# Two-layer transformer block stack with Fourier, MLA and GQA branches

A Trainium2 kernel in Tile, and a series of changes to it. Each change is traced through the code, then its result is given.

The kernel runs two layers, each with Fourier, latent-attention and grouped-query branches, a gated merge, an output projection and a squared-ReLU MLP with adaptive layer norm. Most fp32 matmul operands are split into a rounded `hi` and a remainder `lo`, and `chain` accumulates up to three products per slice in PSUM, mostly in a bank of tag `one`. Weights arrive through `raw` tiles (3 slots) and are mostly split into `wh`/`wl` tiles (5 slots each) on ScalarE and VectorE. Row tiles are written as generators that `skew` advances one step per round, with a `fill` generator stepped after them from round `at` on. Tile derives the waits from the order in which the code reads and writes each tile, and gives slots back after a tile's last access.

## The inputs

The reference program's inputs, by name, type and shape:

~~~text
x: float32 [1, 512, 1024]
c: float32 [1, 1024]
ctx: float32 [1, 256, 1024]
c_ctx: float32 [1024]
w_ada: float32 [2, 1024, 6144]
b_ada: float32 [2, 6144]
w_in: float32 [2, 1024, 4896]
b_gate: float32 [2, 3072]
mla_q_g: float32 [2, 256]
mla_kv_g: float32 [2, 256]
w_uq: float32 [2, 256, 768]
w_uk: float32 [2, 256, 512]
w_uv: float32 [2, 256, 512]
gqa_q_g: float32 [2, 64]
gqa_k_g: float32 [2, 64]
w_fo: float32 [2, 512, 1024]
w_mo: float32 [2, 512, 1024]
w_go: float32 [2, 512, 1024]
w_o: float32 [2, 1024, 1024]
ln1_g: float32 [2, 1024]
ln1_b: float32 [2, 1024]
w1: float32 [2, 1024, 4096]
w2: float32 [2, 4096, 1024]
ln2_g: float32 [2, 1024]
ln2_b: float32 [2, 1024]
~~~

## The kernel

This version passes the check below. Parts that the changes do not touch are left out, as marked.

~~~python
import itertools
import math
from contextlib import ExitStack
import numpy as np
import concourse.bass as bass
import concourse.tile as tile
from concourse import mybir
F32 = mybir.dt.float32
F32R = mybir.dt.float32r
AF = mybir.ActivationFunctionType
ALU = mybir.AluOpType
AXX = mybir.AxisListType.X
AXY = mybir.AxisListType.XY
PSUM = bass.MemoryType.PSUM
DRAM = bass.MemoryType.DRAM
D = 1024
SEQ = 512
CTX = 256
DEPTH = 2
TALL = SEQ + CTX
DFF = 4 * D
EPS = 1e-6
ALPHA = (2.0 * DEPTH) ** 0.25
MLA_SCALE = 96 ** -0.5
OFF_CKV, OFF_KR, OFF_KG, OFF_VG = 0, 256, 288, 416
OFF_F, OFF_CQ, OFF_QG, OFF_GATE = 544, 1056, 1312, 1824
NGRP = 8
def shape_tables():
# ... lines 29 to 35 left out
    cols = np.tile(np.arange(64), SEQ // 64).astype(np.float32)
    def rope(d):
        n = d // 4
        fr = (np.float32(10000.0) ** (-np.arange(n, dtype=np.float32) / np.float32(n))).astype(np.float32)
        ang = np.concatenate([rows[:, None] * fr, cols[:, None] * fr], -1).astype(np.float32)
        return np.cos(ang.astype(np.float64)), np.sin(ang.astype(np.float64))
# ... lines 42 to 63 left out
    def dft(n, k):
        m = (np.arange(n)[:, None] * np.arange(k)[None, :]) % n
        a = 2.0 * np.pi * m / n
        return np.cos(a) / math.sqrt(n), np.sin(a) / math.sqrt(n)
# ... lines 68 to 74 left out
class Act:
    def __init__(self, *parts):
        self.parts = [p if isinstance(p, list) else [(0, p.shape[1], p)] for p in parts]
    def at(self, part, k, sl=slice(None)):
        for k0, k1, t in self.parts[part]:
            if k0 <= k < k1:
                return t[:, k - k0, sl]
    def cols(self, part, sl):
        return [(k0, k1, t[:, :, sl]) for k0, k1, t in self.parts[part]]
class Build:
    def __init__(self, tc, A):
        self.tc, self.nc, self.A = tc, tc.nc, A
        self.es = ExitStack()
        self.n = 0
        self.nsplit = 0
        self.om = {}
    def pool(self, es, name, bufs=1, space=None, side=None):
        kw = {}
        if space is not None:
            kw["space"] = space
        if side is not None:
            kw["side"] = side
        if space is not DRAM:
            kw["reuse_waits"] = "tile"
        return es.enter_context(self.tc.tile_pool(name=name, bufs=bufs, **kw))
    def t(self, pool, shape, tag, dt=F32, bufs=None):
        self.n += 1
        kw = {} if bufs is None else {"bufs": bufs}
        return pool.tile(list(shape), dt, tag=tag, name=f"{tag}_{self.n}", **kw)
    def raw(self, pieces, shape):
        r = self.t(self.wp, shape, "raw", bufs=3)
        for sl, v in pieces:
            self.nc.sync.dma_start(r[sl], v)
        return r
    def split(self, src, shape):
        nc = self.nc
        hi = self.t(self.wp, shape, "wh", F32R, bufs=self.NW)
        lo = self.t(self.wp, shape, "wl", F32R, bufs=self.NW)
        nc.scalar.copy(hi, src)
        nc.vector.tensor_sub(lo, src, hi.bitcast(F32))
        return hi, lo
    def split_to(self, hi, lo, src):
        self.nc.scalar.copy(hi, src)
        self.nc.vector.tensor_sub(lo, src, hi.bitcast(F32))
    def chain(self, out, terms):
        n = len(terms)
        for i, (l, r) in enumerate(terms):
            self.nc.tensor.matmul(out, l, r, start=(i == 0), stop=(i == n - 1))
    def bank(self):
        return self.t(self.ps, [128, 512], "one", bufs=4)
    def two(self):
        return self.t(self.ps, [128, 2, 512], "two", bufs=2)
    def w(self, name, l):
        return self.A[name][l].rearrange("(k p) n -> p k n", p=128)
    def unitsA(self, view, c0, nchunk, K=8):
        for g in range(0, nchunk, 2):
            us = [tuple(self.t(self.wp, [128, K, 128], x, F32R, bufs=self.NW) for x in ("wh", "wl")) for _ in range(2)]
            for q in range(2):
                ks = slice(q * K // 2, (q + 1) * K // 2)
                r = self.raw([(slice(None), view[:, ks, c0 + g * 128:c0 + (g + 2) * 128])], [128, K // 2, 256])
                for u in range(2):
                    self.split_to(us[u][0][:, ks], us[u][1][:, ks], r[:, :, u * 128:(u + 1) * 128])
            yield us[0]
            yield us[1]
    def ahead(self, view, c0, n):
        out = []
        for u in range(n):
            r = self.raw([(slice(None), view[:, :, c0 + u * 128:c0 + (u + 1) * 128])], [128, 8, 128])
            hi, lo = (self.t(self.wx, [128, 8, 128], x, F32R, bufs=self.NX) for x in ("xh", "xl"))
            self.split_to(hi, lo, r)
            out.append((hi, lo))
        return out
    def unitsB(self, view, k0, nk, colpieces):
        ncol = sum(b - a for a, b in colpieces)
        kper = min(1024 // ncol, nk)
        out = []
        for g in range(0, nk, kper):
            n = min(kper, nk - g)
            pieces = []
            c = 0
            for a, b in colpieces:
                pieces.append(((slice(None), slice(None), slice(c, c + b - a)), view[:, k0 + g:k0 + g + n, a:b]))
                c += b - a
            r = self.raw(pieces, [128, n, ncol])
            hi, lo = self.split(r, [128, n, ncol])
            out += [(hi[:, k], lo[:, k]) for k in range(n)]
        return out
    def termsA(self, unit, act, sl=slice(None), K=8):
        hi, lo = unit
        ts = []
        for k in range(K):
            ts += [(hi[:, k, :], act.at(0, k, sl)), (hi[:, k, :], act.at(1, k, sl)), (lo[:, k, :], act.at(0, k, sl))]
        return ts
    def termsB(self, lh, units, cols=slice(None)):
        ts = []
        for k, (hi, lo) in enumerate(units):
            a, b = lh(k)
            ts += [(a, hi[:, cols]), (a, lo[:, cols]), (b, hi[:, cols])]
        return ts
    def rstd(self, ms, n):
        nc = self.nc
        nc.gpsimd.tensor_scalar_add(ms, ms, EPS)
        nc.gpsimd.tensor_tensor(ms, ms, self.mhalf[:, :n], op=ALU.pow)
    def half_stats(self, x, st, i):
        self.nc.vector.bn_stats(st[:, i], x[:, i * 512:(i + 1) * 512])
    def ln_stats(self, x, st=None):
        nc = self.nc
        known = st is not None
        if not known:
            st = self.t(self.sm, [128, 2, 6], "st", bufs=2)
        mv = self.t(self.sm, [128, 2], "mv", bufs=3)
        rs = self.t(self.sm, [128, 1], "rs", bufs=3)
        for i in range(known, 2):
            self.half_stats(x, st, i)
        nc.vector.bn_aggr(mv, st)
        nc.vector.tensor_scalar_add(rs, mv[:, 1:2], EPS)
        nc.gpsimd.tensor_tensor(rs, rs, self.mhalf[:, 0:1], op=ALU.pow)
        return mv[:, 0:1], rs
    def neg_mean(self, mu, rs):
        nb = self.t(self.sm, [128, 1], "nb", bufs=2)
        self.nc.vector.scalar_tensor_tensor(nb, mu, -1.0, rs, op0=ALU.mult, op1=ALU.mult)
        return nb
    def modulate(self, x, pool, cols, act, sl, quick):
        nc = self.nc
        mu, rs = self.ln_stats(x)
        nb = self.neg_mean(mu, rs)
        yield
        xn = self.t(pool, [128, D], "xn", bufs=2)
        nc.scalar.activation(xn, x, AF.Identity, bias=nb, scale=rs)
        yield
        ps = self.two()
        for j in range(8):
            nc.tensor.transpose(ps[:, j // 4, (j % 4) * 128:(j % 4 + 1) * 128], xn[:, j * 128:(j + 1) * 128], self.ident)
        h = self.t(pool, [128, 8, 128], "h", bufs=2)
        for j in range(8):
            src = ps[:, j // 4, (j % 4) * 128:(j % 4 + 1) * 128]
            if quick and j % 2:
                nc.vector.tensor_scalar(h[:, j], src, cols[:, 0, j:j + 1], cols[:, 1, j:j + 1], op0=ALU.mult, op1=ALU.add)
            else:
                nc.scalar.activation(h[:, j], src, AF.Identity, bias=cols[:, 1, j:j + 1], scale=cols[:, 0, j:j + 1])
        yield
        for (k0, k1, hi), (_, _, lo) in zip(act.cols(0, sl), act.cols(1, sl)):
            if quick and k1 - k0 == 8:
                for a in (0, 4):
                    nc.scalar.copy(hi[:, a:a + 4], h[:, a:a + 4])
                    nc.vector.tensor_sub(lo[:, a:a + 4], h[:, a:a + 4], hi[:, a:a + 4].bitcast(F32))
            else:
                nc.scalar.copy(hi, h[:, k0:k1])
                (nc.vector if quick else nc.gpsimd).tensor_tensor(lo, h[:, k0:k1], hi.bitcast(F32), op=ALU.subtract)
    def skew(self, n, start, newest=False, fill=iter(()), at=0):
        live = []
        i = r = 0
        while i < n or live:
            if i < n:
                live.append(start(i))
                i += 1
            for g in live[::-1] if newest else list(live):
                if next(g, self) is self:
                    live.remove(g)
            if r >= at:
                next(fill, None)
            r += 1
    def silu(self):
        nc, A = self.nc, self.A
        cc = self.t(self.sm, [128, 2, 8], "cc", bufs=1)
        nc.sync.dma_start(cc[:, 0, :], A["c"][0].rearrange("(k p) -> p k", p=128))
        nc.scalar.dma_start(cc[:, 1, :], A["c_ctx"].rearrange("(k p) -> p k", p=128))
        th = self.t(self.sm, [128, 2, 8], "th", bufs=1)
# ... lines 243 to 247 left out
    def mod_start(self, pool):
# ... lines 249 to 283 left out
        for s in range(2):
            dst = self.mc[0][0][s]
            nc.vector.tensor_add(dst[:, 1, :], cols[:, s, 0:8], bc[:, 0:8])
            nc.vector.scalar_tensor_tensor(dst[:, 0, :], cols[:, s, 8:16], 1.0, bc[:, 8:16], op0=ALU.add, op1=ALU.add)
    def mod_chunk(self, l, q, streams, pool):
        nc, A = self.nc, self.A
        view = self.w("w_ada", l)
        acc = [self.t(pool, [128, 512], f"macc{s}", bufs=1) for s in range(streams)]
        for g in range(4):
            r = self.raw([(slice(None), view[:, 2 * g:2 * g + 2, q * 512:(q + 1) * 512])], [128, 2, 512])
            for k in range(2):
                for s in range(streams):
                    sc = self.s[:, s, 2 * g + k:2 * g + k + 1]
                    if g == 0 and k == 0:
                        nc.vector.tensor_scalar_mul(acc[s], r[:, k, :], sc)
                    else:
                        nc.vector.scalar_tensor_tensor(acc[s], r[:, k, :], sc, acc[s], op0=ALU.mult, op1=ALU.add)
            yield
        hl = [self.split(acc[s], [128, 512]) for s in range(streams)]
        b = self.raw([(slice(None), A["b_ada"][l, q * 512:(q + 1) * 512].unsqueeze(0))], [1, 512])
        yield
        for s in range(streams):
            ps = self.bank()
            self.chain(ps[:1, :], [(self.one[:, 0:1], x) for x in hl[s]])
            r = acc[s][0:1, :]
            nc.vector.tensor_add(r, ps[:1, :], b)
            nc.sync.dma_start(self.mods[l][s][q * 512:(q + 1) * 512].unsqueeze(0), r)
        yield
    def mod_chunks(self, l, qs, pool):
        for q, streams in qs:
            yield from self.mod_chunk(l, q, streams, pool)
    def load_cols(self, l, sub, s):
        nc = self.nc
        o = 3 * sub * D
        dst = self.mc[l][sub][s]
        m = self.mods[l][s]
        nc.sync.dma_start(dst[:, 1, :], m[o:o + D].rearrange("(k p) -> p k", p=128))
        nc.sync.dma_start(dst[:, 0, :], m[o + D:o + 2 * D].rearrange("(k p) -> p k", p=128))
        nc.vector.tensor_scalar_add(dst[:, 0, :], dst[:, 0, :], 1.0)
    def cfg(self, l):
        self.l = l
        if l == 0:
            self.T, self.NB, self.NH, self.NT = TALL, 384, 2, 6
        else:
            self.T, self.NB, self.NH, self.NT = SEQ, 512, 1, 4
        self.TPH = self.NB // 128
    def block(self, shape, dt=F32R, small=False):
        return self.t(self.hbB if small else self.hbA, shape, "hbB" if small else "hbA", dt)
    def where(self, i):
        h, o = divmod(i, self.TPH)
        return h, slice(o * 128, (o + 1) * 128)
    def halves(self):
        return [(h, slice(h * self.NB, (h + 1) * self.NB)) for h in range(self.NH)]
    def tile_list(self):
        return list(range(self.NT)) + ([4, 5] if self.l else [])
    def xrow(self, l, i):
        if l == 0:
            return self.A["x"][0, i * 128:(i + 1) * 128, :] if i < 4 else self.A["ctx"][0, (i - 4) * 128:(i - 3) * 128, :]
        return self.xs[i]
    def fourier(self, l, hT, units, pre):
        nc, A = self.nc, self.A
        T, NT = self.T, self.NT
        with ExitStack() as es:
# ... lines 347 to 351 left out
            def tables():
# ... lines 353 to 358 left out
                if l == 0:
                    r = self.raw([(slice(None), A["dft_c"])], [128, 2, 2, 256])
                    self.split_to(cc[:, 0], cc[:, 1], r)
            def group(g):
                unit = next(units)
                u = self.t(fp, [128, 2, T], "u", F32R, bufs=2)
# ... lines 365 to 383 left out
                for v, p in ((1, pb), (0, pa)):
                    ts = []
                    for i in range(4):
                        x = [ab[:, q, i, v * 128:(v + 1) * 128] for q in range(2)]
                        ts += [(x[0], cs[:, 0, v, i, :]), (x[0], cs[:, 1, v, i, :]), (x[1], cs[:, 0, v, i, :])]
                    self.chain(p[:, :258], ts)
                sb = self.t(fp, [128, 258], "sb", bufs=2)
                nc.scalar.copy(sb, pb[:, :258])
# ... lines 392 to 394 left out
                if l == 0:
                    p = self.bank()
                    ts = []
                    for i in range(2):
                        for v in range(2):
                            x = [ab[:, q, 4 + i, v * 128:(v + 1) * 128] for q in range(2)]
                            ts += [(x[0], cc[:, 0, v, i, :]), (x[0], cc[:, 1, v, i, :]), (x[1], cc[:, 0, v, i, :])]
                    self.chain(p[:, :256], ts)
                    nc.scalar.copy(f[:, 512:768], p[:, :256])
                nc.sync.dma_start(self.oT[l][0][g], f)
            self.skew(4, group, newest=True)
    def small_proj(self, l, hT, es_mla, es_gqa):
        nc, A = self.nc, self.A
        T, NT = self.T, self.NT
        mp = self.pool(es_mla, f"mla{l}", side="right")
        gp = self.pool(es_gqa, f"gqa{l}", side="right")
        ckvT = self.t(mp, [128, 2, 2, TALL], "ckvT", F32R)
        cqT = self.t(mp, [128, 2, 2, T], "cqT", F32R)
        kr4 = self.t(mp, [128, 2, TALL], "kr4", F32R)
        KH = self.t(gp, [128, 2, 2, TALL], "KH", F32R)
        VG = self.t(gp, [128, 6, 2, 2, 64], "VG", F32R)
        QG = [self.block([128, 8, 384] if l == 0 else [128, 4, 512], small=True) for _ in range(2)]
        self.qgv = (lambda h, i: QG[i // 3][:, h, (i % 3) * 128:(i % 3 + 1) * 128]) if l == 0 else (lambda h, i: QG[h // 4][:, h % 4, i * 128:(i + 1) * 128])
        view = self.w("w_in", l)
        with ExitStack() as es:
            tp = self.pool(es, f"sp{l}")
            def rope_tables(nm, scale):
# ... lines 422 to 438 left out
            def norm(src, ms):
                n = self.t(tp, [128, 256], "cn", bufs=2)
                nc.scalar.activation(n, src, AF.Identity, bias=0.0, scale=ms)
                return n
# ... lines 443 to 451 left out
            def sumsq(ms, src):
                junk = self.t(tp, [128, 256], "qb", bufs=1)
                n = src.shape[-1]
                nc.scalar.activation(junk[:, :n], src, AF.Square, scale=1.0 / math.sqrt(n), accum_out=ms)
            def rope(pool_tag, kn, nh, cos, sin, i, bufs):
                a = self.t(tp, [128, nh, 64], pool_tag + "a", bufs=bufs)
                b = self.t(tp, [128, nh, 64], pool_tag + "b", bufs=bufs)
                bc = lambda t, x, y: t[:, i, x:y].unsqueeze(1).to_broadcast([128, nh, y - x])
                nc.gpsimd.tensor_tensor(a, kn, bc(cos, 0, 64), op=ALU.mult)
                nc.vector.tensor_tensor(b[:, :, 0:32], kn[:, :, 32:64], bc(sin, 0, 32), op=ALU.mult)
                nc.vector.tensor_tensor(b[:, :, 32:64], kn[:, :, 0:32], bc(sin, 32, 64), op=ALU.mult)
                return a, b
            def proj(units, i, n):
                h, ts = self.where(i)
                act = hT[h] if i < NT else self.hTc
                if i >= NT:
                    ts = slice((i - NT) * 128, (i - NT + 1) * 128)
                ps = self.bank()
                self.chain(ps[:, :n], self.termsB(lambda k: (act.at(0, k, ts), act.at(1, k, ts)), units, slice(0, n)))
                return ps
            def ckv(units, tab, i):
                ps = proj(units, i, 256)
                ms = self.t(self.sm, [128, 1], "msc", bufs=2)
                sumsq(ms, ps[:, 0:256])
                self.rstd(ms, 1)
                n = norm(ps[:, 0:256], ms)
                return lambda: normT(n, kvg, ckvT, i)
            def kgvg(units, tab, i):
                ps = proj(units, i, 256)
                ms = self.t(self.sm, [128, 2], "ms", bufs=2)
# ... lines 482 to 492 left out
                def post():
                    s = slice(i * 128, (i + 1) * 128)
                    p = self.bank()
                    for h in range(2):
                        nc.tensor.transpose(p[:, h * 128:(h + 1) * 128], kk[:, h], self.ident)
                    self.split_to(KH[:, :, 0, s], KH[:, :, 1, s], p[:, 0:256].rearrange("p (h t) -> p h t", h=2))
                return post
            def krcq(units, tab, i):
                isq = i < NT
                ps = proj(units, i, 288 if isq else 32)
# ... lines 503 to 518 left out
                def post():
                    s = slice(i * 128, (i + 1) * 128)
                    p = self.bank()
                    nc.tensor.transpose(p[:, 0:128], kr.rearrange("p a b -> p (a b)"), self.ident)
                    self.split_to(kr4[:, 0, s], kr4[:, 1, s], p[:, 0:128])
                    if isq:
                        normT(n, qg, cqT, i)
                return post
            def queries(g):
                def f(units, tab, i):
                    ps = proj(units, i, 256)
                    psv = ps[:, :256].rearrange("p (h d) -> p h d", h=4)
# ... lines 531 to 570 left out
        self.ckvT, self.cqT, self.kr4, self.KH, self.VG, self.QG = ckvT, cqT, kr4, KH, VG, QG
    def gates(self, l, hT, tp):
        nc, A = self.nc, self.A
        bg = self.t(tp, [128, 24], "bg")
# ... lines 575 to 577 left out
        def order():
            late = []
            for j, unit in enumerate(self.unitsA(self.w("w_in", l), OFF_GATE, 24)):
                for h, sl in self.halves():
                    if j >= 24 - self.LATE and h == self.NH - 1:
                        late.append((j, unit, h, sl))
                    else:
                        yield j, unit, h, sl
            yield from late
# ... lines 587 to 596 left out
    def interleave(self, a, na, b, nb):
        done = 0
        for i in range(na):
            next(a, None)
            while done * na < (i + 1) * nb:
                next(b, None)
                done += 1
        for _ in a:
            pass
# ... lines 606 to 609 left out
        def lat(i):
            ps = self.two()
            for th in range(2):
                sl = slice(th * 384, (th + 1) * 384)
                self.chain(ps[:, th, :384], list(zip(qf(i), kf(sl))))
            nm = self.t(self.sm, [128, 1], "nm", bufs=3)
            nc.vector.tensor_reduce(nm, ps[:, :, :384], axis=AXY, op=ALU.max, negate=True)
            nc.scalar.activation(hd["ex"][:, i, :].rearrange("p (a b) -> p a b", a=2), ps[:, :, :384], AF.Exp, bias=nm, scale=1.0, accum_out=rs[:, i, col:col + 1])
# ... lines 618 to 627 left out
    def value_steps(self, hd):
# ... lines 629 to 631 left out
        def tr(tt):
            pt = self.bank()
            for i in range(4):
                nc.tensor.transpose(pt[:, i * 128:(i + 1) * 128], hd["ex"][:, i, tt * 128:(tt + 1) * 128], self.ident)
            self.nsplit += 1
            p = st[tt] = self.t(self.wp, [128, 2, 512], "wh" if self.nsplit % 2 else "wl", F32R, bufs=self.NW)
            self.split_to(p[:, 0], p[:, 1], pt)
# ... lines 639 to 647 left out
        def out(po, sl, n):
            ot = self.t(self.ap, [64, 512], "ot", bufs=2)
            nc.scalar.copy(ot[:, :n], po[64:128, :n])
            nc.vector.tensor_add(dst[:, sl], po[0:64, :n], ot[:, :n])
        def pv(tt):
            if tt == 0:
                st["po"] = self.bank()
            po = st["po"]
            nc.tensor.matmul(po, vf(tt), st[tt][:, 0], start=(tt == 0), stop=False)
            nc.tensor.matmul(po, vf(tt), st[tt][:, 1], start=False, stop=(tt == 5))
            if tt == 5:
                out(po, slice(0, 512), 512)
        def pvc():
            po = self.bank()
            ts = []
            for tt in range(2):
                for q in range(2):
                    ts.append((vf(4 + tt), st["c"][:, q, tt * 256:(tt + 1) * 256]))
            self.chain(po[:, :256], ts)
            out(po, slice(512, 768), 256)
        T = [lambda t=t: tr(t) for t in range(6)]
        V = [lambda t=t: pv(t) for t in range(6)]
# ... lines 670 to 673 left out
    def branch_out(self, l, pool, b):
        nc = self.nc
        NB = self.NB
        view = self.w("w_go" if b else "w_fo", l)
        def rows(sl):
            o = self.t(pool, [128, 4, 2, NB], "bo", F32R)
            for c in range(0, 4, 2):
                r = self.raw([((slice(None), e), self.oT[l][b][c + e][:, sl]) for e in range(2)], [128, 2, NB])
                self.split_to(o[:, c:c + 2, 0], o[:, c:c + 2, 1], r)
            return o
        def weights(j):
            r = self.raw([(slice(None), view[:, :, j * 128:(j + 1) * 128])], [128, 4, 128])
            self.nsplit += 1
            w = self.t(self.wp, [128, 2, 4, 128], "wh" if self.nsplit % 2 else "wl", F32R, bufs=self.NW)
            nc.scalar.copy(w[:, 0], r)
            nc.gpsimd.tensor_tensor(w[:, 1], r, w[:, 0].bitcast(F32), op=ALU.subtract)
            return w
# ... lines 691 to 714 left out
        store()
    def paced(self, gen, num, den):
        n = 0
        while True:
            n += num
            while n >= den:
                n -= den
                next(gen, None)
            yield
    def run_heads(self, heads, fill, then=None):
# ... lines 725 to 728 left out
        for n in range(len(heads) + 1):
            hd = heads[n] if n < len(heads) else None
            nx = heads[n + 1] if n + 1 < len(heads) else None
            S = (hd.get("scores") or self.score_steps(hd)) if hd else []
            T, V = self.value_steps(prev) if prev else ([], [])
            T, V, S = T[::-1], V[::-1], S[::-1]
# ... lines 735 to 753 left out
    def normalise(self, l, branch, grp, rs, pairs):
        nc = self.nc
        NT, T = self.NT, self.T
# ... lines 757 to 778 left out
    def gqa_heads(self, l):
        NT = self.NT
# ... lines 781 to 784 left out
                def qf(i, h=h):
                    q = self.qgv(h, i)
                    return [q, q]
                def kf(sl, grp=grp):
                    return [self.KH[:, grp, 0, sl], self.KH[:, grp, 1, sl]]
                def vf(tt, grp=grp):
                    return self.VG[:, tt, grp].rearrange("p a b -> p (a b)")
# ... lines 792 to 798 left out
            def __missing__(hd, key):
                if g % 2 == 0:
                    st["pairs"][g // 2] = self.t(self.ap, [128, self.T], "op", bufs=3)
                return st["pairs"][g // 2][(g % 2) * 64:(g % 2 + 1) * 64, :]
        fin = (lambda: self.normalise(l, branch, grp, st["rs"], st["pairs"])) if g == 3 else None
        return Head(prep=prep, qf=qf, kf=kf, vf=vf, rs=st["rs"], col=g, fin=fin)
    def mla_weights(self, l):
# ... lines 806 to 810 left out
        ws = {}
        def weights(p):
            raw = self.t(self.wp, [128, 2, 3, 128], "raw", bufs=3)
            nc.sync.dma_start(raw[:, :, 2], wk[:, :, p * 128:(p + 1) * 128])
            for e in range(2):
                no, ro = (0, 64) if e == 0 else (64, 0)
                for d0, s0, n in ((no, 0, 64), (ro, 64, 32), (ro + 32, 80, 16), (ro + 48, 64, 16)):
                    nc.sync.dma_start(raw[:, :, e, d0:d0 + n], wq[:, :, 2 * p + e, s0:s0 + n])
            ws[p] = self.split(raw, [128, 2, 3, 128])
        weights(0)
        self.uvw = uv, ws, weights
    def mla(self, l, ap, fill):
        nc, A = self.nc, self.A
        T, NT, NB = self.T, self.NT, self.NB
        with ExitStack() as es:
# ... lines 826 to 832 left out
            V = [self.block([128, 6, 4, 2, 64], small=(l == 1 and g == 1)) for g in range(2)]
# ... lines 834 to 873 left out
                def qf(i, h=h, e=e):
                    s = slice(i * 128, (i + 1) * 128)
                    qb = qbs[h // 2]
                    return [qb[:, e, 0, s], qb[:, e, 0, s], qb[:, e, 1, s]]
                def kf(sl, e=e):
                    return [kb[e][:, 0, sl], kb[e][:, 1, sl], kb[e][:, 0, sl]]
                def vf(tt, h=h):
                    return V[h // 4][:, tt, h % 4].rearrange("p a b -> p (a b)")
                heads.append(self.head(l, 1, h // 4, h % 4, qf, kf, vf, lambda h=h: prep(h)))
            self.run_heads(heads, fill)
    def merge(self, l):
        nc, A = self.nc, self.A
        T, NB = self.T, self.NB
        M = [Act(*[self.block([128, 8, NB], small=(l == 0 and h == 1)) for _ in range(2)]) for h in range(self.NH)]
# ... lines 888 to 911 left out
    def unitsM(self, name, l):
        b = self
        view = self.w(name, l)
        class G:
            j = 0
            def next(s):
                c = slice(s.j * 256, (s.j + 1) * 256)
                s.j += 1
                r = b.raw([(slice(None), view[:, :, c])], [128, 4, 256])
                return b.split(r, [128, 4, 256])
        return G()
    def affine_rows(self, pool, name, l):
        r = self.t(pool, [128, D], name)
        self.nc.sync.dma_start(r, self.A[name][l].partition_broadcast(128))
        return r
    def ln_affine(self, x, g, b, st):
        nc = self.nc
        mu, rs = self.ln_stats(x, st)
        nc.vector.scalar_tensor_tensor(x, x, mu, g, op0=ALU.subtract, op1=ALU.mult)
        yield
        nc.vector.scalar_tensor_tensor(x, x, rs, b, op0=ALU.mult, op1=ALU.add)
        yield
    def alloc_hT2(self):
        if self.l == 0:
            return Act(self.block([128, 8, self.NB]), self.block([128, 8, self.NB]))
        hi = [(k, k + 4, self.block([128, 4, self.NB], small=True)) for k in (0, 4)]
        lo = self.block([128, 8, self.NB])
        return Act(hi, [(0, 4, lo[:, 0:4]), (4, 8, lo[:, 4:8])])
    def out_proj(self, l, M, rp, lp):
        nc, A = self.nc, self.A
        NT = self.NT
        g1, b1 = self.affine_rows(lp, "ln1_g", l), self.affine_rows(lp, "ln1_b", l)
        view = self.w("w_o", l)
        rows = [self.t(rp, [128, D], "r") for _ in range(NT)]
        sts = [self.t(self.sm, [128, 2, 6], "str", bufs=6) for _ in range(NT)]
        hT = []
        v1 = self.w("w1", l)
        n = self.NB if self.NH == 2 else 256
        pre = []
        def start():
            for unit in self.early:
                ps = self.bank()
                self.chain(ps[:, :n], self.termsA(unit, hT[0], slice(0, n)))
                pre.append(ps)
                yield
        for ch in range(2):
            c = slice(ch * 512, (ch + 1) * 512)
            units = self.unitsB(view, 0, 8, [(ch * 512, (ch + 1) * 512)])
            gm = []
            for s in range(2 if l == 0 else 1):
                g = self.t(lp, [128, 512], f"gm{s}")
                nc.sync.dma_start(g, self.mods[l][s][2 * D + ch * 512:2 * D + (ch + 1) * 512].partition_broadcast(128))
                gm.append(g)
            def part(i):
                h, ts = self.where(i)
                xh = self.t(lp, [128, 512], "xh", bufs=2)
                nc.sync.dma_start(xh, self.xrow(l, i)[:, c])
                ps = self.bank()
                self.chain(ps, self.termsB(lambda k: (M[h].at(0, k, ts), M[h].at(1, k, ts)), units))
                r = rows[i]
                nc.vector.tensor_tensor(r[:, c], ps, gm[0 if i < 4 else 1], op=ALU.mult)
                nc.vector.scalar_tensor_tensor(r[:, c], xh, ALPHA, r[:, c], op0=ALU.mult, op1=ALU.add)
            def last(i):
                part(i)
                yield
                r = rows[i]
                yield from self.ln_affine(r, g1, b1, sts[i])
                nc.sync.dma_start(self.x1[l][i], r)
                h, ts = self.where(i)
                if ts.start == 0:
                    hT.append(self.alloc_hT2())
                yield from self.modulate(r, lp, self.mc[l][1][0 if i < 4 else 1], hT[h], ts, i == NT - 1)
            if ch == 0:
                for i in range(NT):
                    part(i)
                    self.half_stats(rows[i], sts[i], 0)
                self.early = self.ahead(v1, 0, self.NX)
            else:
                fill = start()
                self.skew(NT, last, fill=fill, at=8 if l == 0 else 7)
        for _ in fill:
            pass
        return hT, pre
    def mlp(self, l, hT, pre, rp, lq):
        nc, A = self.nc, self.A
        NT, NB, T = self.NT, self.NB, self.T
        gcf = DFF // NGRP // 128
        v1, v2 = self.w("w1", l), self.w("w2", l)
        acc = [self.t(rp, [128, D], "r") for _ in range(NT)]
        es = ExitStack()
        up = self.pool(es, f"u{l}")
        mods = self.mod_chunks(1, [(q, 2 if q < 4 else 1) for q in range(12)], up) if l == 0 else iter(())
        gms = []
        def w2_terms(U, units, i, half):
            h, o = divmod(i, self.TPH)
            s = slice(o * 128, (o + 1) * 128)
            return self.termsB(lambda k: (U[h][:, k, 0, s], U[h][:, k, 1, s]), units[half])
        for g in range(NGRP):
            if g % 2 == 0:
                U = [self.t(up, [128, gcf, 2, NB], "u", F32R, bufs=self.NH) for _ in range(self.NH)]
            else:
                U = [self.block([128, gcf, 2, NB], small=(l == 0)) for _ in range(self.NH)]
            def w1(j, unit, h, n0, n, ps=None):
                if ps is None:
                    ps = self.bank()
                    self.chain(ps[:, :n], self.termsA(unit, hT[h], slice(n0, n0 + n)))
                a = self.t(up, [128, NB], "relu", bufs=2)
                nc.scalar.activation(a[:, :n], ps[:, :n], AF.Relu)
                nc.vector.scalar_tensor_tensor(a[:, :n], ps[:, :n], 0.0, a[:, :n], op0=ALU.max, op1=ALU.mult)
                self.split_to(U[h][:, j, 0, n0:n0 + n], U[h][:, j, 1, n0:n0 + n], a[:, :n])
                next(mods, None)
            if g == 0:
                us = self.early
                for h, n0, n in [(h, 0, NB) for h in range(2)] if self.NH == 2 else [(0, 0, 256), (0, 256, 256)]:
                    for j, unit in enumerate(us):
                        w1(j, unit, h, n0, n, pre.pop(0) if pre else None)
                for j, unit in enumerate(self.unitsA(v1, len(us) * 128, gcf - len(us)), len(us)):
                    for h in range(self.NH):
                        w1(j, unit, h, 0, NB)
            else:
                for j, unit in enumerate(self.unitsA(v1, g * gcf * 128, gcf)):
                    for h in range(self.NH):
                        w1(j, unit, h, 0, NB)
            if g < NGRP - 1:
                for ch in range(2):
                    c = slice(ch * 512, (ch + 1) * 512)
                    units = {ch: self.unitsB(v2, g * gcf, gcf, [(ch * 512, (ch + 1) * 512)])}
                    for i in range(NT):
                        ps = self.bank()
                        self.chain(ps, w2_terms(U, units, i, ch))
                        if i % 3 == 2:
                            next(mods, None)
                        if g == 0:
                            nc.scalar.copy(acc[i][:, c], ps)
                        else:
                            nc.vector.tensor_add(acc[i][:, c], acc[i][:, c], ps)
            if g == NGRP - 3:
                for _ in mods:
                    pass
            if g == NGRP - 2:
                for i in range(NT):
                    if i in (0, 4):
                        gm = self.t(lq, [128, D], "gm", bufs=1 if l else 2)
                        nc.sync.dma_start(gm, self.mods[l][0 if i < 4 else 1][5 * D:6 * D].partition_broadcast(128))
                        gms.append(gm)
                    x1 = self.raw([(slice(None), self.x1[l][i])], [128, D])
                    nc.gpsimd.tensor_tensor(acc[i], acc[i], gms[-1], op=ALU.mult)
                    nc.vector.scalar_tensor_tensor(acc[i], x1, ALPHA, acc[i], op0=ALU.mult, op1=ALU.add)
        es.close()
        return acc, U, w2_terms, gcf, gms
    def mlp_end(self, l, acc, U, w2_terms, gcf, gms, lp, after, fill):
        nc, A = self.nc, self.A
        NT = self.NT
        v2 = self.w("w2", l)
        g2, b2 = self.affine_rows(lp, "ln2_g", l), self.affine_rows(lp, "ln2_b", l)
        units = {ch: self.unitsB(v2, (NGRP - 1) * gcf, gcf, [(ch * 512, (ch + 1) * 512)]) for ch in range(2)}
        def tile(i):
            r = acc[i]
            for ch in range(2):
                c = slice(ch * 512, (ch + 1) * 512)
                ps = self.bank()
                self.chain(ps, w2_terms(U, units, i, ch))
                t = self.t(lp, [128, 512], "yg", bufs=2)
                nc.vector.tensor_tensor(t, ps, gms[0 if i < 4 else 1][:, c], op=ALU.mult)
                nc.gpsimd.tensor_tensor(r[:, c], r[:, c], t, op=ALU.add)
            yield
            yield from self.ln_affine(r, g2, b2, None)
            yield from after(i, r)
        self.skew(NT, tile, fill=fill, at=7)
        for _ in fill:
            pass
    def run(self):
        tc, nc, A = self.tc, self.nc, self.A
        es = self.es
        self.NW = 5
        self.KEEP = 8
        self.LATE = 3
        cp = self.pool(es, "const")
        self.sm = self.pool(es, "small")
        self.wp = self.pool(es, "w")
        self.ps = self.pool(es, "ps", space=PSUM)
        dp = self.pool(es, "dram", space=DRAM)
# ... lines 1094 to 1109 left out
        T = [TALL, SEQ]
# ... lines 1111 to 1121 left out
        with ExitStack() as e2:
# ... lines 1123 to 1128 left out
            for i in range(6):
# ... lines 1130 to 1138 left out
                nc.scalar.copy(xT[h][:, :, o * 128:(o + 1) * 128], ps.rearrange("p a (b c) -> p (a b) c", b=4))
            fgen = self.unitsA(self.w("w_in", 0), OFF_F, 4)
            first = [next(fgen), next(fgen)]
            for j in range(8):
                for h, segs in ((0, ((0, 384, 0),)), (1, ((0, 128, 0), (128, 384, 1)))):
                    for a, b, s in segs:
                        m = self.mc[0][0][s]
                        nc.gpsimd.tensor_scalar(xT[h][:, j, a:b], xT[h][:, j, a:b], m[:, 0, j:j + 1], m[:, 1, j:j + 1], op0=ALU.mult, op1=ALU.add)
                    self.split_to(hT[h].at(0, j), hT[h].at(1, j), xT[h][:, j, :])
        for l in range(DEPTH):
            self.cfg(l)
            if l == 0:
                self.fourier(l, hT, itertools.chain(first, fgen), [])
            else:
                self.fourier(l, hT, itertools.chain(self.early, self.unitsA(self.w("w_in", l), OFF_F + 256, 2)), pre)
                exf.close()
            em, eg = ExitStack(), ExitStack()
            with ExitStack() as e2:
                gtp = self.pool(e2, f"gt{l}")
                nt = len(self.tile_list())
                gates = self.gates(l, hT, gtp)
                self.interleave(self.small_proj(l, hT, em, eg), 3 * nt + 2 * self.NT, gates, 24 * self.NH - self.LATE)
                heads = self.gqa_heads(l)
                first_scores = heads[0]["scores"] = self.score_steps(heads[0])
                for _ in range(4):
                    first_scores.pop(0)()
                    next(gates, None)
                for _ in gates:
                    pass
            with ExitStack() as ea:
                ap = self.ap = self.pool(ea, f"at{l}")
                steps, calls = 32 * self.NH, 9 * (7 if l == 0 else 6)
# ... lines 1171 to 1178 left out
            M = self.merge(l)
# ... lines 1180 to 1196 left out
            if l == 0:
# ... lines 1198 to 1200 left out
                def after(i, r):
                    if i < 4:
                        nc.sync.dma_start(self.xs[i], r)
                    if not nxt:
                        hb_es.close()
                        self.hbA = self.pool(hb_es, "hbA1", bufs=3)
                        nxt["h"] = [Act(self.block([128, 8, 512]), self.block([128, 8, 512]))]
                        c = self.block([128, 2, 8, 256])
                        self.hTc = Act(c[:, 0], c[:, 1])
                    act, j = (nxt["h"][0], i) if i < 4 else (self.hTc, i - 4)
                    yield from self.modulate(r, lp, self.mc[1][0][0 if i < 4 else 1], act, slice(j * 128, (j + 1) * 128), i == 5)
            else:
                def after(i, r):
                    nc.sync.dma_start(A["out"][0, i * 128:(i + 1) * 128, :], r)
                    yield
            pre = []
            def begin():
                ps = [self.bank() for _ in self.early]
                for s in (slice(0, 256), slice(256, 512)):
                    for unit, p in zip(self.early, ps):
                        self.chain(p[:, s], self.termsA(unit, nxt["h"][0], s))
                        yield
                pre.extend(ps)
            if l == 0:
                self.early = self.ahead(self.w("w_in", 1), OFF_F, 2)
            self.mlp_end(l, acc, U, w2t, gcf, gms, lp, after, begin() if l == 0 else iter(()))
            if l == 0:
                hT = nxt["h"]
            e2.close()
            er.close()
            if l == 0:
# ... lines 1232 to 1236 left out
_INS = ["x", "c", "ctx", "c_ctx", "w_ada", "b_ada", "w_in", "b_gate", "mla_q_g", "mla_kv_g", "w_uq", "w_uk", "w_uv",
        "gqa_q_g", "gqa_k_g", "w_fo", "w_mo", "w_go", "w_o", "ln1_g", "ln1_b", "w1", "w2", "ln2_g", "ln2_b"]
def program(nc, arrays):
    A = {n: nc.dram_tensor(f"in_{n}_dram", a.shape, mybir.dt.from_np(a.dtype), kind="ExternalInput").ap() for n, a in arrays.items()}
    A["out"] = nc.dram_tensor("out_0_dram", (1, SEQ, D), F32, kind="ExternalOutput").ap()
    with tile.TileContext(nc) as tc:
        Build(tc, A).run()
def kernel(**inputs):
    import concourse.bacc as bacc
    from concourse.bass_utils import run_bass_kernel_spmd
    nc = bacc.Bacc("TRN2", target_bir_lowering=False, num_devices=1)
    arrays = {n: np.ascontiguousarray(inputs[n]) for n in _INS}
    arrays.update(shape_tables())
    program(nc, arrays)
    r = run_bass_kernel_spmd(nc, [{f"in_{n}_dram": a for n, a in arrays.items()}], core_ids=[0])
    return r.results[0]["out_0_dram"]
~~~

## The check

Each version is built for the chip and then run in the instruction-level simulator with its race detector on. The run must end, and the outputs must be finite and agree with the reference within bounds. A version can fail by a data race (a PSUM bank conflict among them), a semaphore race, a deadlock, NaN or inf, wrong values, a read of memory that it has not written, or a refusal by the build. The simulator fills memory that was never written with NaN and refuses most reads of bytes that still belong to an earlier tile. Tile gives a tile its slot at its first write; tiles of one tag take their slots in the order in which the code first writes them, while other ready work may be reordered; a deadlock over slots is found when the kernel is built.

## Change 1, to the kernel above

~~~diff
--- before.py
+++ after.py
@@ -221,11 +221,11 @@
             else:
                 nc.scalar.copy(hi, h[:, k0:k1])
                 (nc.vector if quick else nc.gpsimd).tensor_tensor(lo, h[:, k0:k1], hi.bitcast(F32), op=ALU.subtract)
-    def skew(self, n, start, newest=False, fill=iter(()), at=0):
+    def skew(self, starts, start, newest=False, fill=iter(()), at=0):
         live = []
         i = r = 0
-        while i < n or live:
-            if i < n:
+        while i < len(starts) or live:
+            if i < len(starts) and r >= starts[i]:
                 live.append(start(i))
                 i += 1
             for g in live[::-1] if newest else list(live):
@@ -402,7 +402,7 @@
                     self.chain(p[:, :256], ts)
                     nc.scalar.copy(f[:, 512:768], p[:, :256])
                 nc.sync.dma_start(self.oT[l][0][g], f)
-            self.skew(4, group, newest=True)
+            self.skew(range(4), group, newest=True)
     def small_proj(self, l, hT, es_mla, es_gqa):
         nc, A = self.nc, self.A
         T, NT = self.T, self.NT
@@ -930,7 +930,6 @@
         nc.vector.scalar_tensor_tensor(x, x, mu, g, op0=ALU.subtract, op1=ALU.mult)
         yield
         nc.vector.scalar_tensor_tensor(x, x, rs, b, op0=ALU.mult, op1=ALU.add)
-        yield
     def alloc_hT2(self):
         if self.l == 0:
             return Act(self.block([128, 8, self.NB]), self.block([128, 8, self.NB]))
@@ -948,47 +947,62 @@
         v1 = self.w("w1", l)
         n = self.NB if self.NH == 2 else 256
         pre = []
-        def start():
+        units = {}
+        gms = []
+        def weights(ch):
+            c = slice(ch * 512, (ch + 1) * 512)
+            us = units[ch] = []
+            for p in range(4):
+                r = self.raw([(slice(None), view[:, 2 * p:2 * p + 2, c])], [128, 2, 512])
+                if ch and p < self.NX:
+                    hi, lo = (self.t(self.wx, [128, 2, 512], x, F32R, bufs=self.NX) for x in ("xh", "xl"))
+                elif ch and p == 2:
+                    hi, lo = (self.t(lp, [128, 2, 512], x, F32R, bufs=1) for x in ("yh", "yl"))
+                else:
+                    hi, lo = (self.t(self.wp, [128, 2, 512], x, F32R, bufs=self.NW) for x in ("wh", "wl"))
+                self.split_to(hi, lo, r)
+                us += [(hi[:, k], lo[:, k]) for k in range(2)]
+        def part(i, ch):
+            if i in (0, 4) and ch == 0:
+                g = self.t(lp, [128, D], "gm")
+                nc.sync.dma_start(g, self.mods[l][0 if i < 4 else 1][2 * D:3 * D].partition_broadcast(128))
+                gms.append(g)
+            h, ts = self.where(i)
+            c = slice(ch * 512, (ch + 1) * 512)
+            xh = self.raw([(slice(None), self.xrow(l, i)[:, c])], [128, 512])
+            ps = self.bank()
+            self.chain(ps, self.termsB(lambda k: (M[h].at(0, k, ts), M[h].at(1, k, ts)), units[ch]))
+            r = rows[i]
+            nc.vector.tensor_tensor(r[:, c], ps, gms[-1][:, c], op=ALU.mult)
+            nc.vector.scalar_tensor_tensor(r[:, c], xh, ALPHA, r[:, c], op0=ALU.mult, op1=ALU.add)
+            self.half_stats(r, sts[i], ch)
+        def tile(i):
+            part(i, 0)
+            if i == NT - 1:
+                self.early = list(self.unitsA(v1, 0, 4))
+            yield
+            if i < 2:
+                if i == 0:
+                    weights(1)
+                yield
+            part(i, 1)
+            yield
+            r = rows[i]
+            yield from self.ln_affine(r, g1, b1, sts[i])
+            nc.sync.dma_start(self.x1[l][i], r)
+            h, ts = self.where(i)
+            if ts.start == 0:
+                hT.append(self.alloc_hT2())
+            yield from self.modulate(r, lp, self.mc[l][1][0 if i < 4 else 1], hT[h], ts, i == NT - 1)
+        def first():
             for unit in self.early:
                 ps = self.bank()
                 self.chain(ps[:, :n], self.termsA(unit, hT[0], slice(0, n)))
                 pre.append(ps)
                 yield
-        for ch in range(2):
-            c = slice(ch * 512, (ch + 1) * 512)
-            units = self.unitsB(view, 0, 8, [(ch * 512, (ch + 1) * 512)])
-            gm = []
-            for s in range(2 if l == 0 else 1):
-                g = self.t(lp, [128, 512], f"gm{s}")
-                nc.sync.dma_start(g, self.mods[l][s][2 * D + ch * 512:2 * D + (ch + 1) * 512].partition_broadcast(128))
-                gm.append(g)
-            def part(i):
-                h, ts = self.where(i)
-                xh = self.t(lp, [128, 512], "xh", bufs=2)
-                nc.sync.dma_start(xh, self.xrow(l, i)[:, c])
-                ps = self.bank()
-                self.chain(ps, self.termsB(lambda k: (M[h].at(0, k, ts), M[h].at(1, k, ts)), units))
-                r = rows[i]
-                nc.vector.tensor_tensor(r[:, c], ps, gm[0 if i < 4 else 1], op=ALU.mult)
-                nc.vector.scalar_tensor_tensor(r[:, c], xh, ALPHA, r[:, c], op0=ALU.mult, op1=ALU.add)
-            def last(i):
-                part(i)
-                yield
-                r = rows[i]
-                yield from self.ln_affine(r, g1, b1, sts[i])
-                nc.sync.dma_start(self.x1[l][i], r)
-                h, ts = self.where(i)
-                if ts.start == 0:
-                    hT.append(self.alloc_hT2())
-                yield from self.modulate(r, lp, self.mc[l][1][0 if i < 4 else 1], hT[h], ts, i == NT - 1)
-            if ch == 0:
-                for i in range(NT):
-                    part(i)
-                    self.half_stats(rows[i], sts[i], 0)
-                self.early = self.ahead(v1, 0, self.NX)
-            else:
-                fill = start()
-                self.skew(NT, last, fill=fill, at=8 if l == 0 else 7)
+        weights(0)
+        fill = first()
+        self.skew([0, 1, 4, 6, 8, 10][:NT], tile, fill=fill, at=12 if l == 0 else 9)
         for _ in fill:
             pass
         return hT, pre
@@ -1048,6 +1062,8 @@
             if g == NGRP - 3:
                 for _ in mods:
                     pass
+                if l == 0:
+                    self.early = self.ahead(self.w("w_in", 1), OFF_F, 2)
             if g == NGRP - 2:
                 for i in range(NT):
                     if i in (0, 4):
@@ -1077,7 +1093,7 @@
             yield
             yield from self.ln_affine(r, g2, b2, None)
             yield from after(i, r)
-        self.skew(NT, tile, fill=fill, at=7)
+        self.skew(range(NT), tile, fill=fill, at=6)
         for _ in fill:
             pass
     def run(self):
@@ -1221,8 +1237,6 @@
                         self.chain(p[:, s], self.termsA(unit, nxt["h"][0], s))
                         yield
                 pre.extend(ps)
-            if l == 0:
-                self.early = self.ahead(self.w("w_in", 1), OFF_F, 2)
             self.mlp_end(l, acc, U, w2t, gcf, gms, lp, after, begin() if l == 0 else iter(()))
             if l == 0:
                 hT = nxt["h"]
~~~

The change makes `skew` take explicit start rounds, computes both column halves of `out_proj` per tile with weights staged by `weights(ch)`, and moves `ahead` for `w_in` into `mlp`. Two things are to be checked: whether the `wh`/`wl` tiles of `self.early` get slots whose `weights(0)` reads are already written, and whether `first()` runs only after its `hT[0]` columns are written and four `one` banks can be had.

`weights(0)` writes four `wh`/`wl` pairs, read by `part(i, 0)`, the first step of each tile. Tile `NT - 1` starts last, and `self.early = list(self.unitsA(v1, 0, 4))` stands after its own `part(i, 0)`. All readers of the four pairs thus precede the new ones: four slots come back, four are taken. `weights(1)` takes at most the fifth slot, for `p == 3`, since `NX` must be at least 2 for the two units of `ahead`; its last reader is `part(NT - 1, 1)`. Later, in group 0 of `mlp`, the fifth `w1` call is the last read of unit 0, so the two `hl` pairs fit beside units 1 to 3 in five slots.

A tile with `i < 2` writes its `hT` columns seven rounds after its start, a later one six. In layer 0 `first` reads 384 columns, tiles 0 to 2, done in rounds 7, 8 and 10; it starts at 12. In layer 1 it reads tiles 0 and 1, done in 7 and 8; it starts at 9. The last `part(i, 1)` falls in round 11 or 7, and `modulate` uses `two`, so `pre` may keep all four `one` banks.

In `mlp_end` tile 1 ends in round 6 and tile 3 in round 8, the rounds in which `begin` first reads columns 0 to 255 and 256 to 511, and `fill` follows the generators in each round.

Verdict: it passes the check.

Result: the version passed the check.

## Change 2, on top of change 1

~~~diff
--- before.py
+++ after.py
@@ -179,13 +179,12 @@
         self.nc.vector.bn_stats(st[:, i], x[:, i * 512:(i + 1) * 512])
     def ln_stats(self, x, st=None):
         nc = self.nc
-        known = st is not None
-        if not known:
+        if st is None:
             st = self.t(self.sm, [128, 2, 6], "st", bufs=2)
+            for i in range(2):
+                self.half_stats(x, st, i)
         mv = self.t(self.sm, [128, 2], "mv", bufs=3)
         rs = self.t(self.sm, [128, 1], "rs", bufs=3)
-        for i in range(known, 2):
-            self.half_stats(x, st, i)
         nc.vector.bn_aggr(mv, st)
         nc.vector.tensor_scalar_add(rs, mv[:, 1:2], EPS)
         nc.gpsimd.tensor_tensor(rs, rs, self.mhalf[:, 0:1], op=ALU.pow)
~~~

The change makes `ln_stats` compute `bn_stats` only when it allocates `st` itself, and use a passed `st` as it stands. Two things are to be checked: whether both halves of `sts[i]` hold statistics of the finished row before `bn_aggr` reads them, and whether every caller that passes no `st` still gets both halves computed before `bn_aggr`.

`part(i, ch)` ends with `self.half_stats(r, sts[i], ch)`, directly after the `scalar_tensor_tensor` that writes `r[:, c]`. `half_stats` reads columns `i * 512:(i + 1) * 512` for its index, the same 512 columns as `c`, and fills `st[:, ch]`. In `tile`, `part(i, 0)` and `part(i, 1)` both stand before `self.ln_affine(r, g1, b1, sts[i])`, and the next write to `r` is inside `ln_affine`, behind `ln_stats`. Each row has its own `str` tile: six slots for at most six rows. So `bn_aggr` finds both halves of the finished row. The removed loop only repeated index 1 on unchanged data.

`modulate` calls `self.ln_stats(x)`, and `mlp_end` calls `self.ln_affine(r, g2, b2, None)`, which passes the `None` on. Both enter `if st is None:`, take an `st` tile and run `half_stats` for 0 and 1 before `nc.vector.bn_aggr(mv, st)`. The earlier `range(known, 2)` with `known` false covered the same two indices. Tile sees each write of `st` ahead of the read and adds the wait, so every path reads written statistics.

Verdict: it passes the check.

Result: the version passed the check.

## Change 3, on top of change 2

~~~diff
--- before.py
+++ after.py
@@ -1061,8 +1061,6 @@
             if g == NGRP - 3:
                 for _ in mods:
                     pass
-                if l == 0:
-                    self.early = self.ahead(self.w("w_in", 1), OFF_F, 2)
             if g == NGRP - 2:
                 for i in range(NT):
                     if i in (0, 4):
@@ -1236,6 +1234,8 @@
                         self.chain(p[:, s], self.termsA(unit, nxt["h"][0], s))
                         yield
                 pre.extend(ps)
+            if l == 0:
+                self.early = self.ahead(self.w("w_in", 1), OFF_F, 2)
             self.mlp_end(l, acc, U, w2t, gcf, gms, lp, after, begin() if l == 0 else iter(()))
             if l == 0:
                 hT = nxt["h"]
~~~

The change moves the `ahead` call that loads two `w_in` units for layer 1 from group `NGRP - 3` of `mlp` to just before `mlp_end`. Two things are to be checked: whether `self.early` is set to these units before the body of `begin` first reads it, and whether the `xh`/`xl` and `raw` tiles can get slots at the new place.

`begin()` in the call of `mlp_end` only creates a generator; its body first runs at `next(fill, None)`, in round 6 of that `skew`. The assignment `self.early = self.ahead(self.w("w_in", 1), OFF_F, 2)` stands on the line before the call. Until then `self.early` names the four `w1` units of `out_proj`, which `mlp` reads as `us` in group 0 only. Since the name is rebound before `begin` looks at it, `begin` takes two units and two banks, and the `wh` slots of the old units are free after group 0.

The call writes two `xh`/`xl` pairs, as many as at the former place. The tiles of these tags before them come from `weights(1)` in `out_proj`, whose last reader is `part(NT - 1, 1)`, ahead of all of `mlp`. Its two `raw` tiles share three slots with those of `mlp`, such as the `x1` rows of group 6 and the units of group 7. Each of those is read by the instructions that follow it, already written by then. Every wait points to earlier code, so the slots come free.

Verdict: it passes the check.

Result: the version passed the check.

## Change 4, on top of change 2

~~~diff
--- before.py
+++ after.py
@@ -1061,8 +1061,6 @@
             if g == NGRP - 3:
                 for _ in mods:
                     pass
-                if l == 0:
-                    self.early = self.ahead(self.w("w_in", 1), OFF_F, 2)
             if g == NGRP - 2:
                 for i in range(NT):
                     if i in (0, 4):
~~~

The change removes from `mlp` the call of `ahead` that assigns two layer 1 `w_in` units to `self.early`. Two things are to be checked: whether `self.early` holds the `w_in` units that `begin()` and `fourier` expect when they read it, and whether the tiles it names still own their slots at that point.

In layer 0 `out_proj` sets `self.early = list(self.unitsA(v1, 0, 4))`, and `mlp` no longer rebinds the name. `begin` therefore asks for four banks and chains over four units of `w1` columns where `w_in` columns are meant. That alone would give wrong sums, but the build does not get so far.

Those units are `wh`/`wl` tiles. As `begin` in `mlp_end` still reads them, they hold four of the `NW` = 5 slots throughout `mlp`. The two `hl` pairs of a `mod_chunk` can pass through the fifth slot in turn, since each chain needs one pair. In group 0 `unitsB(v2, ...)` with 512 columns has `kper` 2 and makes two `wh` tiles: the first takes slot five, the second waits.

Each row tile's chain needs both. Tiles 0 to 3 can at most open the four `one` banks, and none can finish. Tiles 4 and 5 get no bank, yet must read the first `wh` tile before it is released. The other four slots wait for `begin`, whose `one` tiles are first written after these. The circle is closed.

Verdict: it deadlocks.

Result: the version deadlocked.

~~~text
DeadlockException: Deadlock detected!
Tile wh_1704_9219 (needed by I-9221, InstTensorCopy from kernel.py::113) is waiting for a slot of tag 'wh' of pool 'w' (bufs=5); all of that tag's slots are held by wh_1627_8738, wh_1629_8740, wh_1633_8754, wh_1635_8756, wh_1701_9213.
Tile one_1711_9285 (needed by I-9286, InstMatmult from kernel.py::122) is waiting for a slot of tag 'one' of pool 'ps' (bufs=4); all of that tag's slots are held by one_1706_9223, one_1707_9237, one_1708_9251, one_1710_9271.
Tile raw_1727_9380 (needed by I-9381, InstDMACopy from kernel.py::107) is waiting for a slot of tag 'raw' of pool 'w' (bufs=3); all of that tag's slots are held by raw_1703_9217, raw_1714_9319, raw_1717_9325.
If the tiles on a line above must be live at the same time, raise bufs= for their tag or give some of them another tag.
[cut]
~~~

## Change 5, on top of change 2

~~~diff
--- before.py
+++ after.py
@@ -1236,6 +1236,8 @@
                         self.chain(p[:, s], self.termsA(unit, nxt["h"][0], s))
                         yield
                 pre.extend(ps)
+            if l == 0:
+                self.early = self.ahead(self.w("w_in", 1), OFF_F, 2)
             self.mlp_end(l, acc, U, w2t, gcf, gms, lp, after, begin() if l == 0 else iter(()))
             if l == 0:
                 hT = nxt["h"]
~~~

The change adds a second call of `ahead` for the same two layer 1 `w_in` units just before `mlp_end`, keeping the call inside `mlp`. Two things are to be checked: whether the first call's `xh`/`xl` tiles release their slots so that the second call's tiles can be written, and whether `begin()` and `fourier` read only tiles that still own their slots.

The first call, in group `NGRP - 3`, writes two `xh` and two `xl` tiles through `split_to`: `scalar.copy` writes `hi`, `tensor_sub` reads it and writes `lo`. `mlp` reads `self.early` only under `if g == 0`, which lies behind this group, and the second call rebinds the name before `mlp_end`. A tile is released after all its accessors, here just the `split_to` instructions. The second call wants two pairs of the same tags, a number the version it starts from already keeps at once. If it must reuse these slots, it waits only for instructions that stand earlier. Its two `raw` tiles are likewise read by their own `split_to`.

`begin()` creates a generator whose body starts in round 6 of `mlp_end`, so it evaluates `self.early` after the second assignment. `fourier` receives `itertools.chain(self.early, ...)` in layer 1, later still. Both calls name the same view and `OFF_F`, so the values are those intended. The reads by `begin`, and any by `fourier`, are accessors of the second tiles and keep them in their slots until the last of them is done, so live tiles are read.

Verdict: it passes the check.

Result: the version passed the check.
